# A change to a kernel

A Trainium2 kernel in Tile. Each change is traced through the code before it is run; then its result is given, and at the end why.

## The inputs

From the reference program:

~~~python
D_MODEL = 2048
BATCH = 1
SEQ = 256
DEPTH = 1
CHUNK = 64
Q_BLOCK = 128
EPS = 1e-6
ROPE_THETA = 10000.0
RET_HEADS = 8
RET_QK_DIM = 128
RET_V_DIM = 256
RET_QK_W = RET_HEADS * RET_QK_DIM
RET_V_W = RET_HEADS * RET_V_DIM
MLA_HEADS = 16
Q_LORA = 512
KV_LORA = 512
QK_NOPE = 128
QK_ROPE = 64
V_HEAD = 128
MLA_QK_DIM = QK_NOPE + QK_ROPE
MLA_V_W = MLA_HEADS * V_HEAD
D_FF = 4 * D_MODEL
IN_SPLITS = (RET_QK_W, RET_QK_W, RET_V_W, RET_V_W, Q_LORA, KV_LORA, QK_ROPE, D_MODEL, D_MODEL)
N_IN = sum(IN_SPLITS)
kernel_name = "hybrid_retention_mla_gated_encoder"
_drawn_inputs = setup_inputs
def setup_inputs(seed: int = 0) -> dict:
    key = jax.random.key(seed)
    ks = jax.random.split(key, 20)
    f32 = jnp.float32
    def nrm(k, shape, fan_in):
        return jax.random.normal(k, shape, f32) * (fan_in ** -0.5)
    def gain(k, shape):
        return 1.0 + 0.02 * jax.random.normal(k, shape, f32)
    x = jax.random.normal(ks[0], (BATCH, SEQ, D_MODEL), f32)
    start = jax.random.randint(ks[1], (BATCH, 1), 0, 4096, dtype=jnp.int32)
    positions = (start + jnp.arange(SEQ, dtype=jnp.int32)[None, :]).astype(jnp.int32)
    return {
        "x": x,
        "positions": positions,
        "norm_mix_g": gain(ks[2], (DEPTH, D_MODEL)),
        "w_in": nrm(ks[3], (DEPTH, D_MODEL, N_IN), D_MODEL),
        "ret_norm_g": gain(ks[4], (DEPTH, RET_V_W)),
        "w_ret_o": nrm(ks[5], (DEPTH, RET_V_W, D_MODEL), RET_V_W),
        "q_a_norm_g": gain(ks[6], (DEPTH, Q_LORA)),
        "w_q_b": nrm(ks[7], (DEPTH, Q_LORA, MLA_HEADS * MLA_QK_DIM), Q_LORA),
        "kv_a_norm_g": gain(ks[8], (DEPTH, KV_LORA)),
        "w_kv_b": nrm(ks[9], (DEPTH, KV_LORA, MLA_HEADS * (QK_NOPE + V_HEAD)), KV_LORA),
        "w_mla_o": nrm(ks[10], (DEPTH, MLA_V_W, D_MODEL), MLA_V_W),
        "w_out": nrm(ks[11], (DEPTH, D_MODEL, D_MODEL), D_MODEL),
        "norm_mlp_g": gain(ks[12], (DEPTH, D_MODEL)),
        "w_up": nrm(ks[13], (DEPTH, D_MODEL, D_FF), D_MODEL),
        "w_down": nrm(ks[14], (DEPTH, D_FF, D_MODEL), D_FF),
        "norm_f_g": gain(ks[15], (D_MODEL,)),
    }
def setup_inputs(seed=0):
    import zlib
    import numpy as np
    out = dict(_drawn_inputs(seed))
    spreads = {}
    factors = {'norm_mix_g': 3.887,
     'ret_norm_g': 22.912,
     'q_a_norm_g': 24.533,
     'kv_a_norm_g': 26.908,
     'norm_mlp_g': 12.366,
     'norm_f_g': 20.905}
    for name, (base, spread) in spreads.items():
        noise = np.random.default_rng([zlib.crc32(name.encode()), seed]).standard_normal(out[name].shape)
        drawn = base * np.exp(spread * noise) if base else spread * noise
        out[name] = __import__('jax').numpy.asarray(drawn.astype(out[name].dtype))
    for name, factor in factors.items():
        out[name] = (out[name] * factor).astype(out[name].dtype)
    return out
~~~

## The kernel

This version passes the check below. Parts that the changes do not touch are left out, as marked.

~~~python
import itertools
import math
from contextlib import ExitStack
import numpy as np
import concourse.bass as bass
import concourse.bacc as bacc
import concourse.tile as tile
from concourse import mybir
from concourse._compat import with_exitstack
from concourse.bass_utils import run_bass_kernel_spmd
F32 = mybir.dt.float32
F32R = mybir.dt.float32r
BF16 = mybir.dt.bfloat16
I32 = mybir.dt.int32
AF = mybir.ActivationFunctionType
ALU = mybir.AluOpType
P = 128
S = 256
D = 2048
KT = D // P
LORA = 512
LT = LORA // P
RH = 8
MH = 16
CHUNK = 64
DFF = 8192
FT = DFF // P
SU = 3
SJ = KT // 2
ST = SU * 1024 // P
EARLY, LATE = 6, 2
AHEAD = 4
PAIRED = 6
MAKE = 9, 2 * EARLY + 18
SUMS = (4, 7, 10), (0, 1, 2)
MANUAL = {getattr(mybir.EngineType, n) for n in ('Activation', 'DVE', 'PE', 'SP', 'Pool')}
SSF = 68
DP = FT // 2
KP = KT // 2
# ... lines 40 to 50 stand in the diff
EPS = 1e-6
QK_SCALE = float(192.0 ** -0.5)
LOWEST = -3.4e38
WARM = 8
MASKED = -3.0e38
MAGIC = 12582912.0
INV_2PI = float(np.float32(1.0 / (2.0 * math.pi)))
C1 = 6.25
C2 = 17.0 / 512.0
C3 = float(np.float32(2.0 * math.pi - C1 - C2))
PI_F = 3.1415925
V_MIX, V_RET, V_QA, V_KV, V_MLP, V_INV = 0, 16, 32, 36, 40, 56
N_VEC = 60
FIRSTS = 6
XN = (9, 13)
ANGLES = (0,) * 6 + (2,) * 8 + (0, 0)
FILL = 1, 1, 1, 1, 1, 1, 1, 1
LEAD = S + FIRSTS * P
C_ID, C_MASK = 0, 128
N_CONST = 512
def _consts():
    c = np.zeros((P, N_CONST), np.float32)
    c[:, C_ID : C_ID + P] = np.eye(P)
    p = np.arange(P)
    own = np.where(p[None, :] // CHUNK <= p[:, None] // CHUNK, 0.0, MASKED)
    c[:, C_MASK : C_MASK + 128] = own
    c[:, C_MASK + 256 : C_MASK + 384] = own
    return c
def _rope_cols():
    c = np.zeros((P, 4), np.float32)
    p = np.arange(P)
    inv64 = (10000.0 ** (-np.arange(64, dtype=np.float64) / 64)).astype(np.float32)
    inv32 = (10000.0 ** (-np.arange(32, dtype=np.float64) / 32)).astype(np.float32)
    c[:, 0] = np.tile(inv64, 2)
    c[:, 1] = np.tile(inv32, 4)
    c[:, 2] = np.where(p < 64, 1.0, -1.0)
    c[:, 3] = np.where(p % 64 < 32, 1.0, -1.0)
    return c
def _decay():
    lg = np.log(1.0 - 2.0 ** (-5.0 - np.arange(RH)))[None, :, None, None]
    m = np.arange(P)[:, None, None, None]
    n = np.arange(P)[None, None, None, :]
    diag = np.where(
        n // CHUNK < m // CHUNK, 0.0, np.exp(lg * np.abs(n - m))
    )
    diag = np.where(n // CHUNK > m // CHUNK, np.exp(lg * (n - m)), diag)
    off = np.exp(lg * (n + P - m))
    d = np.concatenate([diag, off], axis=2) * 128.0 ** -0.5
    return np.ascontiguousarray(d.reshape(P, RH, 256).astype(np.float32))
@with_exitstack
def block_kernel(ctx: ExitStack, tc: tile.TileContext, A):
    nc = tc.nc
    V, SC, G, PE = nc.vector, nc.scalar, nc.gpsimd, nc.tensor
    act = ctx.enter_context(tc.tile_pool(name="act", bufs=6))
    wp = ctx.enter_context(tc.tile_pool(name="wp", bufs=3))
    cp = ctx.enter_context(tc.tile_pool(name="cp", bufs=1))
    pmm = ctx.enter_context(tc.tile_pool(name="pmm", bufs=4, space=bass.MemoryType.PSUM))
    pat = ctx.enter_context(tc.tile_pool(name="pat", bufs=4, space=bass.MemoryType.PSUM))
    def big(name, dt=F32, shape=(P, KT, S)):
        return act.tile(list(shape), dt, tag="act16", name=name)
    class Pair:
        def __init__(self, name):
            self.t = [big(f"{name}{i}", F32R, (P, KT // 2, 2, S)) for i in range(2)]
        def both(self, k):
            return self.t[k // 8][:, k % 8].rearrange("p j n -> p (j n)")
        def hi(self, k, sl=slice(None)):
            return self.t[k // 8][:, k % 8, 0, sl]
        def lo(self, k, sl=slice(None)):
            return self.t[k // 8][:, k % 8, 1, sl]
        def span(self, k, n):
            b = self.t[k // 8][:, k % 8 : k % 8 + n]
            return b[:, :, 0], b[:, :, 1]
    class Lora:
        def __init__(self, t):
            self.t = t
        def both(self, k):
            return self.t[:, k].rearrange("p j n -> p (j n)")
        def hi(self, k, sl=slice(None)):
            return self.t[:, k, 0, sl]
        def lo(self, k, sl=slice(None)):
# ... lines 131 to 134 left out
        return pat.tile([P, 512], F32, tag="at", name=name)
# ... lines 136 to 138 left out
        dt, bufs = (F32, 5) if kind == "raw" else (F32R, 4)
        return wp.tile(shape, dt, tag=kind, bufs=bufs, name=f"{kind}{uid[0]}")
    def weights(src, shape, into=None):
        raw = wtile("raw", shape)
# ... lines 143 to 160 left out
    def t_unit(out, src, x):
        ws = [weights(src[:, half * HK : (half + 1) * HK], [P, HK, P]) for half in range(2)]
        for half, w in enumerate(ws):
            t_pass1(out, w, x, half * HK, HK, half == 0)
        for half, w in enumerate(ws):
# ... lines 166 to 175 left out
    def n_unit(outs, src, x, k0, nk, start, stop):
        for kh in range(0, nk, 2):
            w = weights(src[:, kh : kh + 2], [P, 2, 512])
            first, last = start and kh == 0, stop and kh == nk - 2
            for t, out in enumerate(outs):
                n_tile(out, w, x, t, k0 + kh, 2, first, last)
# ... lines 182 to 189 left out
    def combine(pair, j, o, pool=None):
        n = o.shape[1]
        if pool:
            x, q = (
                pool.tile([P, n, 2, 2, P], F32, tag=f"mix{i}", bufs=1, name=f"mix{i}{uid[0]}_{j}") for i in range(2)
# ... lines 195 to 197 left out
            x, q = wtile("raw", [P, n, 2, 2, P]), wtile("raw", [P, n, 4, P])
# ... lines 199 to 212 left out
    class Combos:
# ... lines 214 to 217 left out
        def make(self, c):
            if c % 2 == 0:
                self.t.append(big(f"{self.name}{c // 2}", F32R, (P, KT // 4, 2, 4, P)))
# ... lines 221 to 228 left out
    slot = [0]
    env = {}
    def rings(pool, more, sraw, forms, big=None):
        slot[0] = -1
# ... lines 233 to 246 left out
    class Step:
# ... lines 248 to 253 left out
            self.rb = wtile("raw", [P, 2, 512])
# ... lines 255 to 257 left out
                self.ra = wtile("raw", [P, 2, 512])
# ... lines 259 to 262 left out
        def prep(self, part):
            if part == 0:
                V.tensor_tensor(
                    out=self.fa, in0=self.rb[:, 1:].to_broadcast([P, 2, 512]), in1=self.ra, op=ALU.add
                )
                self.middle()
            r = (self.ra, self.fa, self.fb, self.rb[:, :1])[part]
            hi, lo = pair([P, r.shape[1], 512])
            split(hi, lo, r)
            self.ws[part] = hi, lo
            if part == 0:
                V.tensor_tensor(out=self.fb[:, 0], in0=self.fa[:, 0], in1=self.ra[:, 1], op=ALU.add)
                V.tensor_tensor(out=self.fb[:, 1], in0=self.fb[:, 0], in1=self.rb[:, 0], op=ALU.add)
        def middle(self):
            pass
        def mm(self, part):
# ... lines 279 to 283 left out
            first, last = self.j == 0, self.j == SJ - 1
            for f, i, o in PRODUCTS:
                if i == part:
                    ah, al = self.x.get(f, self.j)
                    q = self.qs[f]
                    PE.matmul(q, ah, hi[:, o], start=first, stop=False)
# ... lines 290 to 294 left out
    class Banks:
# ... lines 296 to 312 left out
    class Tokens:
        def __init__(self, pair, j, sets):
            self.pair, self.j, self.sets = pair, j, sets
# ... lines 316 to 318 left out
        mix = prep = cut = load
# ... lines 320 to 322 left out
        def get(self, f):
            if f in Combos.RAW:
                return self.block(*Combos.RAW[f])
            c = self.sets[self.j]
            return c[:, 0, Combos.FORM[f]], c[:, 1, Combos.FORM[f]]
    class Eight:
        def __init__(self, banks, src, h, into=None):
            self.banks, self.src, self.h, self.into, self.raw, self.ws = banks, src, h, into, {}, {}
        def load(self, part):
            if part == self.h.direct:
                self.h.load()
            self.raw[part] = wtile("raw", [P, 2, 512])
            nc.sync.dma_start(self.raw[part], self.src[:, 1:3] if part else self.src[:, 0::3])
        def prep(self, part):
            if part == 0:
                self.h.prep()
            if self.into:
                if part == 0:
                    self.over = big(f"over{uid[0]}", F32R, (P, 2, 2, 2, 512))
                hi, lo = self.over[:, part, 0], self.over[:, part, 1]
            else:
                hi, lo = pair([P, 2, 512])
            split(hi, lo, self.raw.pop(part))
            self.ws[part] = hi, lo
        def add(self, part, t, c):
            hi, lo = self.ws[part]
            i = c if part else 1 - c
            self.banks.add(ROLE[t, c], self.h.block(part, t), (hi[:, i], lo[:, i]))
        def mm(self, part):
            for t in range(2):
                for c in range(2):
                    self.add(part, t, c)
            self.ws.pop(part)
            self.after(part)
        def after(self, part):
            pass
    class Seven(Step):
        def __init__(self, banks, src, h, n, end=None):
            super().__init__(None, src, None, n, None, end)
            self.banks, self.h = banks, h
        def load(self, part):
            if part == 0:
                self.h.load()
            super().load(part)
        def prep(self, part):
            if part == 0:
                self.h.mix()
                self.h.prep()
            super().prep(part)
        def middle(self):
            self.h.cut()
# ... lines 374 to 385 left out
        banks.rest = {(0, 0): q5, (0, 1): e, (1, 0): f, (1, 1): t3}
# ... lines 387 to 394 left out
    later = []
    def soon(n):
        for entry in list(later):
            entry[0] -= 1
            if entry[0] < 0:
                later.remove(entry)
                entry[1]()
    def stream(parts, after):
        loaded = prepped = 0
        for n, (it, h) in enumerate(parts):
# ... lines 405 to 408 left out
            while prepped < min(len(parts), n + ahead + 1):
                parts[prepped][0].prep(parts[prepped][1])
# ... lines 411 to 414 left out
    def product(parts, name, src, x, sets, tmp, at, done, order):
        count = sum(isinstance(p, Seven) for p, h in parts if h == 0)
        for half in range(len(at)):
            banks = Banks(name, half, KP, len(at[half]))
            def end(banks=banks, half=half):
                sums = partial(banks, tmp)
                late = max(at[half]) > KP - 3
                later.extend([d if late else 2 * d + 1, lambda: next(sums)] for d in range(2))
            def last(part, banks=banks, half=half):
                if part:
                    for t in range(2):
                        for c in range(2):
                            later.append([2 * t + c, lambda t=t, c=c: done(banks, t, c, 2 * half + c)])
            s = list(range(len(sets)))[: len(at[half])]
            n = [j for j in order if j not in s]
            for m in range(KP):
                if m in at[half]:
                    j = s.pop(0)
                    st = Seven(banks, src[half, j], Tokens(x, j, sets), count, end if m == max(at[half]) else None)
                    parts += [(st, h) for h in range(4)]
                    count += 1
                else:
                    j = n.pop(0)
                    st = Eight(banks, src[half, j], Tokens(x, j, sets))
# ... lines 439 to 508 left out
    firsts = [(mmps if j < 4 else atps)(f"first{j}") for j in range(FIRSTS)]
# ... lines 510 to 512 left out
    def angles():
        V.tensor_copy(posf, posi)
        yield
        for j, (ang, kk) in enumerate(turned):
# ... lines 517 to 530 left out
    with tc.manual_schedule(engines=MANUAL):
        rows, turning = [], angles()
        def fetch(k):
            t = lead0[:, N_VEC:] if k == 0 else wtile("raw", [P, LEAD])
            d = N_VEC + k * LEAD
            cuts = {0: (-N_VEC, S, S + 3 * P, LEAD), 1: (0, S + 3 * P, LEAD)}.get(k, (0, LEAD))
            for c0, c1 in zip(cuts, cuts[1:]):
                o = N_VEC if k == 0 else 0
                nc.sync.dma_start((lead0 if k == 0 else t)[:, o + c0 : o + c1], A["lead"][:, d + c0 : d + c1])
            rows.append(t)
# ... lines 541 to 546 left out
        for k in range(KT):
            if k > 1:
                fetch(k)
            if k == 4:
                nc.sync.dma_start(posi, A["positions"].partition_broadcast(P))
            elif k == 10:
                nc.sync.dma_start(con, A["con"])
            if k in XN:
                r = XN.index(k)
                nc.sync.dma_start(xn[:, r], A["x"][r * P : (r + 1) * P])
# ... lines 557 to 572 left out
            for _ in range(ANGLES[k]):
                next(turning, None)
# ... lines 575 to 593 left out
    def table(j):
# ... lines 595 to 605 left out
        tabs.append((cos, sin))
# ... lines 607 to 623 left out
    class Turned:
        def __init__(self, u):
            self.u, self.raw, self.ws = u, {}, {}
        def load(self, part):
            self.raw[part] = wtile("raw", [P, HK, P])
            nc.sync.dma_start(self.raw[part], A["w_rqk"][self.u][:, part * HK : (part + 1) * HK])
        def prep(self, part):
            hi, lo = pair([P, HK, P])
            split(hi, lo, self.raw.pop(part))
            self.ws[part] = hi, lo
        def mm(self, part):
# ... lines 635 to 639 left out
            if part:
# ... lines 641 to 644 left out
                if i:
                    later.append([1, lambda: rope(qk[:, :, h], vals.pop(h), *tabs[0], 64)])
    vals = {}
    rv = big("rv", shape=(P, 2, D))
    def tokens(out, act):
        def done(banks, t, c, col):
            o = out[:, t, col * 512 : (col + 1) * 512]
            V.tensor_tensor(out=o, in0=banks.q[ROLE[t, c]], in1=banks.rest[t, c], op=ALU.add)
            later.append([1, lambda: SC.activation(o, o, act, scale=rx[:, t : t + 1])])
        return done
    def run(parts, after=lambda n: None):
        with tc.manual_schedule(engines=MANUAL):
            stream(parts, after)
            while later:
                soon(0)
    def room(name, more, sraw, big=None):
        ctx = ExitStack()
        pool = ctx.enter_context(tc.tile_pool(name=name, bufs=1))
        tmp = pool.tile([P, 4, 512], F32, name=f"{name}sums")
# ... lines 664 to 666 left out
    sums = big("sumsa", shape=(P, 8, 512))
    tmp = sums[:, :4]
    rings(None, 2, False, sums[:, 4:].rearrange("p (a b) n -> p a b n", a=2), spare)
    xs = [xc[:, i] for i in range(3)]
    parts = [(t, h) for t in map(Turned, range(FIRSTS, 2 * RH)) for h in range(2)]
    product(parts, "rv", A["w_rv"], x, xs, tmp, SEVEN["rv"], tokens(rv, AF.Copy), range(KP))
# ... lines 673 to 675 left out
    def gates(banks, t, c, col):
# ... lines 677 to 680 left out
        later.append([1, lambda: SC.activation(o, o, AF.Silu, scale=rx[:, t : t + 1])])
    product(parts, "rg", A["w_rg_s"], x, xs, tmp, SEVEN["rg"], gates, range(KP))
    making = iter([])
    def after(n):
# ... lines 685 to 692 left out
        next(making, None)
# ... lines 694 to 698 left out
    def n_cols(name, src, x, c, between=()):
        pss = [mmps(f"{name}{c}{t}") for t in range(2)]
        todo = iter(between)
        for kq in range(4):
            n_unit(pss, src[4 * c + kq], x, 4 * kq, 4, kq == 0, kq == 3)
            fn = next(todo, None)
# ... lines 705 to 708 left out
    def lora_norm(s, parts):
# ... lines 710 to 715 left out
        for i, (t, c0, ps) in enumerate(parts):
# ... lines 717 to 745 left out
    def compress():
        for t in range(2):
            pkv.append([mmps(f"kv{t}"), mmps(f"kw{t}")])
        for k in range(0, KT, 2):
            for half in range(2):
                w = weights(A["w_ckv"][k // 2, half], [P, 2, 288])
# ... lines 752 to 761 left out
    def queries():
        pcq.extend(atps(f"cq{t}") for t in range(2))
        for k in range(0, KT, 2):
            w = weights(A["w_cq"][k // 2], [P, 2, 512])
# ... lines 766 to 770 left out
            else:
                next(making, None)
# ... lines 773 to 782 left out
    if True:
        preps, sds, ons = {}, {}, {}
        def ret_gates():
            for g in range(2, RH // 2):
                pss = [mmps(f"rg{g}{t}") for t in range(2)]
                for kq in range(4):
                    for kh in range(2):
                        src = A["w_rg"][4 * g - 8 + kq][:, 2 * kh : 2 * kh + 2]
# ... lines 791 to 797 left out
        def ret_prep(h):
# ... lines 799 to 806 left out
            nc.sync.dma_start(dec, A["dec"][:, h])
# ... lines 808 to 829 left out
            on = rp.tile([P, 2, S], F32, tag="on", bufs=3, name=f"on{h}")
# ... lines 831 to 860 left out
        for h in range(RH):
            next(gates, None)
# ... lines 863 to 867 left out
            for _ in range(FILL[h]):
                next(gates, None)
            ret_values(h)
        next(kvs)
        next(kvs)
        ret_out(RH - 2)
        next(kvs)
        next(kvs)
# ... lines 876 to 878 left out
    for _ in range(4):
        next(kvs)
# ... lines 881 to 894 left out
    xs.append(xd[:, 0])
    parts = product([], "gr", A["w_gret"], x, xs, tmp, SEVEN["gr"], tokens(m1, AF.Sigmoid), range(KP))
    def after(n):
# ... lines 898 to 904 left out
        if n >= gm_at + 1:
            next(turning, None)
    product(parts, "yr", A["w_ret_o"], ry, [yc[:, i] for i in range(yc.shape[1])], tmp, SEVEN["yr"], gated, range(KP))
    gm_at = len(parts)
    gm = cc = None
    product(
        parts, "gm", A["w_gmla"], x, xs, tmp, SEVEN["gm"], lambda *a: tokens(gm, AF.Sigmoid)(*a), range(KP)
# ... lines 912 to 917 left out
    with ExitStack() as mctx:
# ... lines 919 to 927 left out
        for j, b in enumerate(sides):
# ... lines 929 to 931 left out
        for j, b in enumerate(sides):
# ... lines 933 to 936 left out
        def mla_scores(h):
# ... lines 938 to 949 left out
            for j, sl in enumerate(parts):
# ... lines 951 to 954 left out
            for j, sl in enumerate(parts):
# ... lines 956 to 960 left out
            for j, sl in enumerate(parts):
# ... lines 962 to 987 left out
        def mla_projections(g):
            j0 = 2 * (g % 2)
            raw = rope_pool.tile([P, 2, S], F32, tag="val", bufs=2, name=f"raw{g}")
            for i, ps in lora_pair(A["w_qpe"][g // 2, :, j0 : j0 + 2], cq, g == 0):
                join(raw[:, i], ps)
                if i:
# ... lines 994 to 996 left out
                    for j, b in enumerate(sides):
# ... lines 998 to 1007 left out
            for jj in range(2):
                js = slice(2 * jj, 2 * jj + 2)
                qh = []
                for i, ps in lora_pair(A["w_qn"][g, :, js], cq, g == jj == 0):
# ... lines 1012 to 1016 left out
                    qh.append((q0[:, :P], qs))
                    yield
                for i, ps in lora_pair(A["w_kn"][g, :, js], ckv, g == jj == 0):
# ... lines 1020 to 1027 left out
            for kh in range(2):
                n_unit(pss, A["w_v"][g, :, 2 * kh : 2 * kh + 2], ckv, 2 * kh, 2, kh == 0, kh == 1)
# ... lines 1030 to 1036 left out
        mob = [Banks("mo", half, KP, n) for half, n in enumerate((0, 4))]
        def mla_out_begin():
            rings(None, 0, False, None)
            todo = itertools.chain(*(combine(my, 2 * i, msets[:, 2 * i : 2 * i + 2]) for i in range(2)))
            for j in range(6):
                d = Eight(mob[0], A["w_mla_o"][0, j], Tokens(my, j, None))
                for part in range(2):
                    d.load(part)
                    d.prep(part)
                    d.mm(part)
                    if 2 * j + part >= MADE:
                        next(todo, None)
# ... lines 1049 to 1055 left out
        def mla_attention(g):
            plan = {}
            slots = SLOTS[g == 3]
            for fn, when in zip((mla_scores, mla_turn, mla_values), slots):
                for i in range(4):
                    plan.setdefault(when[i], []).append((fn, 4 * g + i))
# ... lines 1062 to 1065 left out
        def interleave(a, b):
            for _ in a:
                next(b, None)
# ... lines 1069 to 1084 left out
    def mlp_turn(c, jj, d, ps=atps):
        kt = 4 * c + 2 * jj
        pT = transposed(f"ht{c}{jj}", hn, kt, ps)
        def cut():
            for j in range(2):
                g = vec[:, V_MLP + kt + j : V_MLP + kt + j + 1]
                split(hT.hi(kt + j), hT.lo(kt + j), pT[:, j * S : (j + 1) * S], scale=g)
        later.append([d, cut])
    def merge_turn(c, jj, ps):
        kt = 4 * c + 2 * jj
        pT = transposed(f"mt{c}{jj}", gm, kt, ps)
        later.append([1, lambda: split(*mg.span(kt, 2), pT.rearrange("p (j n) -> p j n", j=2))])
# ... lines 1097 to 1107 left out
    def at(n, fn):
        plan.setdefault(n, []).append(fn)
# ... lines 1110 to 1121 left out
    def summed(c, t, ps):
        h = entry(c, t)
        V.tensor_tensor(out=h, in0=ps, in1=h, op=ALU.add)
        later.append([0, lambda: SC.activation(ps, h, AF.Square, accum_out=ssh[:, t, c : c + 1])])
    class Chunk:
        def __init__(self, c, m, outs):
            self.c, self.m, self.outs = c, m, outs
        def load(self, part):
            self.raw = wtile("raw", [P, 2, 512])
            k = self.m % 2 * 2
            nc.sync.dma_start(self.raw, A["w_out"][4 * self.c + self.m // 2][:, k : k + 2])
        def prep(self, part):
            self.w = pair([P, 2, 512])
            split(*self.w, self.raw)
        def mm(self, part):
            c, m, outs = self.c, self.m, self.outs
            if m == 0:
                outs.extend(atps(f"wo{c}{t}") for t in range(2))
            for t in range(2):
                n_tile(outs[t], self.w, mg, t, 2 * m, 2, m == 0, m == 7)
            if m == 7:
                later.extend([t * (c == 0), lambda t=t: summed(c, t, outs[t])] for t in range(2))
    def over(banks):
        def fn(part):
            if part:
                for i, (t, c) in enumerate(((0, 0), (1, 0), (0, 1), (1, 1))):
                    later.append([i, lambda t=t, c=c: merged(banks, t, c)])
        return fn
    def in_pairs(banks, src, x, seq, used, then, over):
        count, steps = sum(k == 7 for k, _ in seq), 0
        for k, j in seq:
            h = Tokens(x, j, used)
            if k == 7:
                steps += 1
                def end():
                    sums = partial(banks, wsums)
                    later.extend([d, lambda: next(sums)] for d in range(2))
                    then()
                it = Seven(banks, src[j], h, steps - 1, end if steps == count else None)
                parts.extend((it, part) for part in range(4))
            else:
                it = Eight(banks, src[j], h)
                parts.extend((it, part) for part in range(2))
        if over:
            it.after = over
    def mo_half(half, seq):
        used = [msets[:, i] for i in range(4)]
        in_pairs(mob[half], A["w_mla_o"][half], my, seq, used, lambda: None, over(mob[half]))
# ... lines 1170 to 1175 left out
    def chunks(c):
        outs = []
        parts.extend((Chunk(c, m, outs), 0) for m in range(8))
# ... lines 1179 to 1182 left out
    def raised():
# ... lines 1184 to 1187 left out
        later.extend([2 + t, lambda t=t: fn(t)] for t in range(2))
    def ended(part):
        if part:
            for i, (c, t) in enumerate(((0, 0), (0, 1), (1, 0), (1, 1))):
                later.append([i, lambda t=t, c=c: summed(2 + c, t, wob.q[ROLE[t, c]])])
    seq = [(7 if j in FINAL else 8, j) for j in FORDER]
    used = {j: wsets[:, i] for i, j in enumerate(FINAL)}
    def final(seq, then):
        return in_pairs(wob, A["w_out_s"], mg, seq, used, raised, then)
# ... lines 1197 to 1200 left out
    at(base + 1, lambda: nc.sync.dma_start(hn, A["x"].rearrange("(t p) d -> p t d", p=P)))
    for i in range(4):
        at(base + 3 + i, lambda i=i: merge_turn(2 + i // 2, i % 2, atps))
    at(base + FSETS, lambda: makings.append(combine(mg, FINAL[0], wsets[:, :2])))
    for jj in range(2):
        at(mid + 9, lambda jj=jj: mlp_turn(0, jj, jj + 1))
    at(base + MAKE0, lambda: makings.append(hc.make(0)))
# ... lines 1208 to 1213 left out
    at(off + 2, lambda: makings.append(hc.make(1)))
# ... lines 1215 to 1220 left out
    hid = [
        hidd.tile([P, 2, S], F32, name=f"hid{i}") if i in WHOLE else hidd.tile([P, 2, 2, S], F32, name=f"hid{i}")
# ... lines 1223 to 1225 left out
    def store(pair, t):
        if pair in WHOLE:
# ... lines 1228 to 1234 left out
        later.append([1, rest])
# ... lines 1236 to 1243 left out
    class Unit:
        def __init__(self, i, order, between=None):
            self.i, self.order, self.between, self.raw, self.ws = i, order, between, {}, {}
        def load(self, part):
            self.raw[part] = wtile("raw", [P, HK, P])
            k = (part ^ self.order) * HK
            nc.sync.dma_start(self.raw[part], A["w_up"][self.i][:, k : k + HK])
        def prep(self, part):
            hi, lo = pair([P, HK, P])
            split(hi, lo, self.raw.pop(part))
            self.ws[part] = hi, lo
# ... lines 1255 to 1265 left out
        def evict(self):
# ... lines 1267 to 1272 left out
            V.tensor_tensor(out=u[:, n], in0=t[:, 0], in1=t[:, 1], op=ALU.add)
            def rest():
                for f in (AF.Relu, AF.Square):
                    SC.activation(u[:, n : n + 1], u[:, n : n + 1], f)
                if n:
                    store(pair, open_pairs.pop(pair))
            later.append([2, rest])
    turns = []
    def turn(u, jj):
        pT = atps(f"zt{u}{jj}")
        for j in range(2):
            kt = 2 * jj + j
            for t in range(2):
                o = j * S + t * P
                src = zo[:, 0, 2 * t + kt // 4, kt % 4 * P : kt % 4 * P + P]
                PE.transpose(pT[:, o : o + P], src, ident)
        square(4 * u + jj, pT)
    def step(u, j, qs):
        def end():
            sums = s_end(qs, zo[:, 0].rearrange("p (t c) n -> p t c n", t=2), zo[:, 1])
            next(sums)
            later.extend([d, lambda: next(sums)] for d in SUMS[u == SU - 1])
            turns.extend(lambda jj=jj: turn(u, jj) for jj in range(4))
        def between():
            if turns and j:
                turns.pop(0)()
        return Step(qs, A["w_up_s"][u, j], hc, j, between, end)
    def drain(n):
        def fn(part):
            for _ in range(n[part]):
                turns.pop(0)()
        return fn
    early = [Unit(i, 1) for i in range(EARLY)]
    parts += [(e, h) for h in range(2) for e in early]
    units = list(range(EARLY, FT - ST - LATE))
    slots = [(u, j, h) for u in range(SU) for j in range(SJ) for h in (1, 3)][:-1]
    whole = [t for t in slots if t[2] == 3]
    room = len(units) - len(whole)
    halves = [t for t in slots if t[2] == 1]
    if room >= 0:
        use = set(whole) | {halves[i * len(halves) // room] for i in range(room)}
    else:
        use = {t for t in whole if t[1] != PAIRED or t[0] >= -room}
    for u in range(SU):
        qs = {}
        for j in range(SJ):
            st = step(u, j, qs)
            for h in range(4):
                parts.append((st, h))
                if (u, j, h) in use:
                    un = Unit(units.pop(0), 0)
                    parts += [(un, 0), (un, 1)]
    assert not units
    for n, i in enumerate(range(FT - ST - LATE, FT - ST)):
        un = Unit(i, 0, drain(((0, 1), (1, 2))[n]))
        parts += [(un, 0), (un, 1)]
    down = len(parts)
    combs, sets = {}, {}
    ssf = cp.tile([P, 2, SSF], F32, name="ssf")
    rf = cp.tile([P, 2], F32, name="rf")
    class Hidden:
        def __init__(self, j):
            self.j = j
            self.direct = j not in WHOLE
        def load(self):
            if self.direct:
                self.t = hp.tile([P, 2, 2, S], F32R, tag="dd", bufs=5, name=f"dd{uid[0]}")
                nc.sync.dma_start(self.t.bitcast(F32), hid[self.j])
            else:
                self.raw = held(f"hl{uid[0]}")
                nc.sync.dma_start(self.raw, hid[self.j])
        def prep(self):
            if not self.direct:
                self.t = hp.tile([P, 2, 2, S], F32R, tag="ds", bufs=2, name=f"ds{uid[0]}")
                split(self.t[:, 0], self.t[:, 1], self.raw)
        def mix(self):
            self.q = None
            if self.j not in sets:
                if self.direct:
                    self.raw = held(f"hl{uid[0]}")
# ... lines 1353 to 1360 stand in the diff
                r = self.raw.rearrange("p k (t n) -> p (k t) n", t=2)
                V.tensor_tensor(
                    out=q[:, :2], in0=r[:, :1].to_broadcast([P, 2, P]), in1=r[:, 1:3], op=ALU.subtract
                )
                V.tensor_tensor(out=q[:, 2], in0=q[:, 1], in1=r[:, 1], op=ALU.subtract)
                V.tensor_tensor(out=q[:, 3], in0=q[:, 2], in1=r[:, 3], op=ALU.add)
        def cut(self):
            if self.q is not None:
                split(sets[self.j][:, 0], sets[self.j][:, 1], self.q)
        def block(self, k, t):
            ts = slice(t * P, (t + 1) * P)
            return self.t[:, 0, k, ts], self.t[:, 1, k, ts]
        def get(self, f):
            if f in Combos.RAW:
                return self.block(*Combos.RAW[f])
# ... lines 1376 to 1381 stand in the diff
        def narrow(self, t, c):
            last = mmps("dnlast")
            for q, cs in ((self.banks.q[ROLE[t, c]], slice(0, 256)), (last, slice(256, 512))):
                own = q is last
                for part, (hi, lo) in self.ws.items():
                    i = c if part else 1 - c
                    ah, al = self.h.block(part, t)
                    q = q[:, :256]
                    PE.matmul(q, ah, hi[:, i, cs], start=own and part == 0, stop=False)
                    PE.matmul(q, ah, lo[:, i, cs], start=False, stop=False)
                    PE.matmul(q, al, hi[:, i, cs], start=False, stop=part == 1)
            return last
    def residual(half, t, c):
        o = (2 * half + c) * 512
        return hn2[:, t, o : o + 512]
    def fold(half, t, c, p):
        h = residual(half, t, c)
        V.scalar_tensor_tensor(h, in0=p, scalar=rh2[:, t : t + 1], in1=h, op0=ALU.mult, op1=ALU.add)
    def finish(half, t, c, n, lo=0, hi=512):
        h = residual(half, t, c)[:, lo:hi]
        ps = both[half].q[ROLE[t, c]][:, lo:hi]
        V.scalar_tensor_tensor(h, in0=ps, scalar=rh2[:, t : t + 1], in1=h, op0=ALU.mult, op1=ALU.add)
        def square():
            o = gt[:, 1, c * 512 + lo : c * 512 + hi] if half else ps
            SC.activation(o, h, AF.Square, accum_out=ssf[:, t, n : n + 1])
        return square
    def scale(t, c):
        h = residual(0, t, c)
        V.tensor_tensor(out=h, in0=h, in1=gt[:, 0, c * 512 : (c + 1) * 512], op=ALU.mult)
    def placed(seven, at):
        s, n = list(seven), [j for j in (*range(ST // 2, DP), *range(ST // 2)) if j not in seven]
        return [(s if m in at else n).pop(0) for m in range(DP)]
    def sums(t, n):
        r = rf[:, t : t + 1]
        if n == 2:
            V.reduce_sum(r, ssf[:, t, :3], axis=mybir.AxisListType.X)
            V.tensor_scalar(r, r, 1.0 / D, EPS, op0=ALU.mult, op1=ALU.add)
            return
        V.scalar_tensor_tensor(r, in0=ssf[:, t, n : n + 1], scalar=1.0 / D, in1=r, op0=ALU.mult, op1=ALU.add)
        if n == 4:
            G.tensor_tensor(out=r, in0=r, in1=negh[:, :1], op=ALU.pow)
    def normalize(t, lo, hi, eng=nc.sync):
        r = rf[:, t : t + 1]
        o = hn2[:, t, lo:hi]
        if lo < 1024:
            SC.activation(o, o, AF.Copy, scale=r)
        else:
# ... lines 1429 to 1439 stand in the diff
        def end(banks=banks):
            sums = partial(banks, gt[:, 1].rearrange("p (i n) -> p i n", i=4))
# ... lines 1442 to 1449 stand in the diff
            elif half and m == 1:
                hooks[len(parts)] = len(FETCH)
            if m in at:
                st = Seven(banks, A["w_down"][half, j], Hidden(j), count, end if m == max(at) else None)
                parts += [(st, h) for h in range(4)]
                count += 1
            elif half and m >= DP - KEPT:
# ... lines 1457 to 1463 stand in the diff
        for fn in plan.pop(n, ()):
            fn()
        if makings and (n < off + 2 * EARLY or n % 2 == 0):
            if next(makings[0], makings) is makings:
                makings.pop(0)
        if n == off - 1:
            wctx.close()
            zd = zctx.enter_context(tc.tile_pool(name="zd", bufs=1))
            env["forms"] = big("forms", shape=(P, 4, 2, 512))
        if n == down - 8:
            zctx.close()
            hp = ctx.enter_context(tc.tile_pool(name="hp", bufs=1))
        if n == off + 3:
            keep = hidd.tile([P, 2, D], F32, name="hnkeep")
            SC.dma_start(keep, hn)
            zo = big("zo", shape=(P, 2, 4, 512))
        elif n - off in MAKE:
            makings.append(hc.make(2 + MAKE.index(n - off)))
        at = hooks.get(n, -1)
        if at == 0:
            hn2 = big("hn2", shape=(P, 2, D))
            gt = big("gt", shape=(P, 2, D))
        if 0 <= at < 4:
            t, part = at % 2, slice(at // 2 * 1024, at // 2 * 1024 + 1024)
            nc.sync.dma_start(hn2[:, t, part], keep[:, t, part])
        elif at == 4:
            nc.sync.dma_start(gt[:, 0], A["norm_f_g"].partition_broadcast(P))
        elif at == len(FETCH):
            for t in range(2):
                for c in range(2):
                    def one(t=t, c=c):
                        later.append([1, finish(0, t, c, c)])
                    later.append([2 * t + c, one])
                    later.append([6 + 2 * t + c, lambda t=t, c=c: scale(t, c)])
    zo = keep = hn2 = gt = hp = zd = None
    rings(zp, MORE, True, wforms)
    with tc.manual_schedule(engines=MANUAL):
        stream(parts, after)
        assert not later
        for t in range(2):
            for c in range(2):
                for d in kept:
                    if (t, c) == (1, 1) and d is kept[-1]:
                        tail = d.narrow(t, c)
                        continue
                    for part in range(2):
                        d.add(part, t, c)
                if c == 0:
                    finish(1, t, 0, 2)()
                    if t:
                        for i in range(2):
                            normalize(0, 512 * i + 1024, 512 * i + 1536)
                            normalize(0, 512 * i, 512 * i + 512)
                    sums(t, 2)
                else:
                    square = finish(1, t, 1, 3, 0, 256)
                    square()
                    square = finish(1, t, 1, 4, 256, 512)
                    if t:
                        h = residual(1, 1, 1)[:, 256:]
                        V.scalar_tensor_tensor(
                            h, in0=tail[:, :256], scalar=rh2[:, 1:], in1=h, op0=ALU.mult, op1=ALU.add
                        )
                    square()
                    sums(t, 3)
                    sums(t, 4)
        for lo, hi in ((1024, 1280), (0, 256), (1280, 2048), (256, 1024)):
            normalize(1, lo, hi, SC if lo < 1024 else nc.sync)
def _t_units(w):
    k, n = w.shape
    return np.ascontiguousarray(w.reshape(k // P, P, n // P, P).transpose(2, 1, 0, 3))
def _n_units(w):
    k, n = w.shape
    u = w.reshape(k // 512, 4, P, n // 512, 512).transpose(3, 0, 2, 1, 4)
    return np.ascontiguousarray(u.reshape(-1, P, 4, 512))
def _s_steps(w):
    k, n = w.shape
    b = w.reshape(k // 256, 2, P, n // 1024, 2, 512)
    q = np.stack([b[:, 0, :, :, 1], b[:, 1, :, :, 0], b[:, 1, :, :, 1], b[:, 0, :, :, 0]], axis=3)
    return np.ascontiguousarray(q.transpose(2, 0, 1, 3, 4))
def _cols(v):
    return np.asarray(v).reshape(-1, P).T
def kernel(x, positions, norm_mix_g, w_in, ret_norm_g, w_ret_o, q_a_norm_g, w_q_b,
           kv_a_norm_g, w_kv_b, w_mla_o, w_out, norm_mlp_g, w_up, w_down, norm_f_g):
# ... lines 1548 to 1560 left out
    ins = {
# ... lines 1562 to 1586 left out
        "w_down": _s_steps(np.asarray(w_down)[0]),
# ... lines 1588 to 1590 left out
    A = {
        n: nc.dram_tensor(n, a.shape, mybir.dt.from_np(a.dtype), kind="ExternalInput").ap()
        for n, a in ins.items()
    }
    A["out"] = nc.dram_tensor("out", (S, D), F32, kind="ExternalOutput").ap()
    with tile.TileContext(nc, schedule_with_timeline_sim=True) as tc:
        block_kernel(tc, A)
    res = run_bass_kernel_spmd(nc, [ins], core_ids=[0])
    return np.asarray(res.results[0]["out"]).reshape(1, S, D)
~~~

## The check

Each version is built for the chip and then run in the instruction-level simulator with its race detector on. The run must end, and the outputs must be finite and agree with the reference within bounds. A version can fail by a data race, a semaphore race, a deadlock, NaN or inf, wrong values, a read of memory that it has not written, or a refusal by the build. The simulator fills memory that was never written with NaN and refuses most reads of bytes that still belong to an earlier tile. Tile gives a tile its slot at its first write; tiles of one tag take their slots in the order in which the code first writes them, while other ready work may be reordered; a deadlock over slots is found when the kernel is built.

## Change 1, to the kernel above

~~~diff
--- before.py
+++ after.py
@@ -40,11 +40,12 @@
 XC = 2, 10
 EARLIES = 7, 15, 60
 SEVEN = {"rg": ((2, 4, 5),), "rv": ((2, 4, 5), (2, 4, 5)), "gr": ((1, 3, 5, 6), (2, 4, 5)), "yr": ((2, 4, 5), (2, 4, 5)), "gm": ((3, 5, 6), (2, 4, 5))}
-DS = (3, 6, 8, 11, 13, 16, 18, 20, 22, 24, 26), (3, 5, 7, 9, 11, 13, 15, 17, 19, 21, 23, 25, 27)
+DS = (3, 6, 8, 11, 13, 16, 18, 20, 22, 24, 26), (3, 5, 7, 9, 11, 13, 15, 17, 19, 21, 23, 25, 27, 28)
 MADE, MERGE, MORDER = 5, 1, ((8, 4), (8, 5), (7, 0), (8, 6), (7, 1), (7, 2), (7, 3), (8, 7))
 FINAL, FORDER, FSETS, HEAD, MAKE0 = (4, 5), (0, 1, 2, 3, 6, 4, 5, 7), 8, 3, 35
 WHOLE = (14, 17, 20, 23, 26, 30, 31, 8, 9, 10, 11)
-EVERY = 3
+BORDER = (28, 29, 30)
+ENDS = ((1, 5), (3, 7)), ((0, 2), (1, 3))
 FETCH = 3, 6, 10, 13, 16
 KEPT = 3
 MORE = 3
@@ -1353,8 +1354,8 @@
                     V.tensor_tensor(
                         out=self.raw, in0=self.t[:, 0].bitcast(F32), in1=self.t[:, 1].bitcast(F32), op=ALU.add
                     )
-                n = len(sets) % len(WHOLE)
-                if len(sets) < len(WHOLE) and n % 4 == 0:
+                n = len(sets)
+                if n % 4 == 0:
                     combs[n // 4] = big(f"comb{n // 4}", F32R, (P, 4, 2, 4, P))
                 sets[self.j] = combs[n // 4][:, n % 4]
                 self.q = q = held(f"dq{uid[0]}").rearrange("p k (t n) -> p (k t) n", t=2)
@@ -1376,6 +1377,13 @@
             i = {5: 0, 2: 1, 6: 2, 4: 3}[f]
             c = sets[self.j]
             return c[:, 0, i], c[:, 1, i]
+    class Sets(Eight):
+        def prep(self, part):
+            super().prep(part)
+            if part == 0:
+                self.h.mix()
+            else:
+                self.h.cut()
     class Kept(Eight):
         def mm(self, part):
             pass
@@ -1429,11 +1437,9 @@
             V.scalar_tensor_tensor(o, in0=o, scalar=r, in1=gt[:, 0, lo:hi], op0=ALU.mult, op1=ALU.mult)
         eng.dma_start(A["out"][t * P : (t + 1) * P, lo:hi], o)
     both = [Banks("dn", half, DP, len(at)) for half, at in enumerate(DS)]
-    extra = [j for j in range(DP) if j not in WHOLE][: len(DS[1]) - len(WHOLE)]
-    again = list(WHOLE)
-    for i, j in enumerate(extra):
-        again.insert(EVERY * (i + 1) - 1, j)
-    orders = placed(WHOLE, DS[0]), placed(again, DS[1])
+    first = placed(WHOLE, DS[0])
+    extra = [first[m] for m in BORDER]
+    orders = first, placed([*WHOLE, *extra], DS[1])
     hooks, kept, count = {}, [], 0
     for half, banks in enumerate(both):
         at = DS[half]
@@ -1442,8 +1448,9 @@
             def spread(t):
                 for c in range(2):
                     fold(banks.half, t, c, banks.rest[t, c])
-            later.extend([2 * d + 1, lambda: next(sums)] for d in range(2))
-            later.extend([2 * d + 5, lambda d=d: spread(d)] for d in range(2))
+            for (n, m), d in zip(ENDS[banks.half], range(2)):
+                later.append([n, lambda: next(sums)])
+                later.append([m, lambda d=d: spread(d)])
         for m, j in enumerate(orders[half]):
             if half == 0 and m in FETCH:
                 hooks[len(parts)] = FETCH.index(m)
@@ -1457,7 +1464,7 @@
                 kept.append(Kept(banks, A["w_down"][half, j], Hidden(j), m != DP - 2))
                 parts += [(kept[-1], h) for h in range(2)]
             else:
-                d = Eight(banks, A["w_down"][half, j], Hidden(j))
+                d = (Eight if half or m not in BORDER else Sets)(banks, A["w_down"][half, j], Hidden(j))
                 parts += [(d, h) for h in range(2)]
     def after(n):
         nonlocal zo, keep, hn2, gt, hp, zd
~~~

### Trace

1. The hunks in order.
   - Constants: `DS[1]` gains 28, going from 13 to 14 entries. `EVERY` goes. `BORDER = (28, 29, 30)` and `ENDS` come in.
   - `Hidden.mix`: `n = len(sets)` no longer wraps at `len(WHOLE)`, and `big(f"comb{n // 4}", ...)` now runs at every multiple of 4. It touches the tag "act16" of pool `act`, and `combs` and `sets`.
   - New class `Sets(Eight)`: calls `h.mix()` after part 0 and `h.cut()` after part 1.
   - `orders`: `extra` is now `first[28..30]`, appended after `WHOLE`.
   - `end()`: the delays come from `ENDS`. It touches `later`, `gt[:, 1]` and `banks.rest`.
   - Half 0, m in `BORDER`: `Sets` replaces `Eight`.

2. Orders. `DP` = 64 // 2 = 32, `ST` = 3 * 1024 // 128 = 24, `ST // 2` = 12. For `placed(WHOLE, DS[0])` the list `n` is 12, 13, 15, 16, 18, 19, 21, 22, 24, 25, 27, 28, 29, 0, 1, 2, 3, 4, 5, 6, 7, which is 21 entries, and 32 - 11 = 21. The non-seven positions are 0, 1, 2, 4, 5, 7, 9, 10, 12, 14, 15, 17, 19, 21, 23, 25, 27, 28, 29, 30, 31. Position 28 is the 18th, so `first[28..30]` = 4, 5, 6 and `extra` = [4, 5, 6].

3. Half 1 has 11 + 3 = 14 sevens for the 14 entries of `DS[1]`, and 18 others for 18 places. Neither `pop(0)` runs dry. The sevens are m = 3: 14, 5: 17, 7: 20, 9: 23, 11: 26, 13: 30, 15: 31, 17: 8, 19: 9, 21: 10, 23: 11, 25: 4, 27: 5, 28: 6. Is m = 28 also taken as kept? `m in at` is tested first, and the kept range begins at 32 - 3 = 29. The kept units are j = 2, 3, 7, none in `WHOLE`. This closes. Each j occurs once per half, so the sum over K stays complete.

4. Does `Sets.prep(0)` read `h.t` before it exists? For j = 4, `direct` is True, and `Eight.load` calls `self.h.load()` when `part == self.h.direct`, which is part 1. `mix` in part 0 therefore needs `load(1)` to have been called already. The load loop of `stream` is in lines left out. `AHEAD = 4` is consistent with loads running ahead of preps, but no printed line proves the distance. Where it does, Tile orders the DMA into `dd` before the add that reads `self.t[:, 0].bitcast(F32)`. `Hidden.raw` and `Eight.raw` belong to different objects, so `self.raw.pop(part)` is unaffected.

5. Which set is made when? In half 0 the last seven is at m = 26, so 11 sets exist before m = 28.
   - m = 28 (j = 4): n = 11, 11 % 4 = 3, set is `combs[2][:, 3]`. `comb2` was made at n = 8, so the index exists.
   - m = 29 (j = 5): n = 12, 12 % 4 = 0, a new tile `comb3` is requested, and the set is `combs[3][:, 0]`.
   - m = 30 (j = 6): n = 13, `combs[3][:, 1]`.
   
   In half 1, `if self.j not in sets` is false for all 14, and `self.q = None` keeps `cut` idle. The reads by `get` name regions written under the same j, so the indices are right.

6. Is there a slot for `comb3`? `comb` has shape (P, 4, 2, 4, P) F32R, i.e. 4096 elements, 16 KiB per partition, under "act16". The pool is `tc.tile_pool(name="act", bufs=6)`, so six live tiles at most. `comb3` is first written at `split(sets[self.j][:, 0], ...)` in `cut` at half 0, m = 29, part 1. The holders at that point:
   - `hn2`: created at hook 0 (m = 3 of half 0), written by DMA, read until `normalize` at the end.
   - `gt`: first filled at hook 4 (m = 16 of half 0), read by `normalize` at the end.
   - `comb0`: holds 14, 17, 20, 23, read last in half 1 at m = 9.
   - `comb1`: holds 26, 30, 31, 8, read last in half 1 at m = 17.
   - `comb2`: holds 9, 10, 11, 4, read last in half 1 at m = 25.
   - `forms`: see the next step.

7. Is `forms` still live? `env["forms"] = big("forms", shape=(P, 4, 2, 512))` runs at `n == off - 1`, right after `wctx.close()`. All of `after` is printed from there on, and nothing in it rebinds `env["forms"]`. Its 4 x [P, 2, 512] is the shape of two pairs of `self.fa` and `self.fb`, which `Step.prep` writes as [P, 2, 512]. Earlier, `rings` was given `sums[:, 4:]` viewed as 2 x [P, 2, 512] for products with `Seven`. It was given None in `mla_out_begin`, which issues only `Eight`.

8. The lines binding `fa` and `fb` are left out, but that pattern puts them in `forms`. `Seven.prep` calls `super().prep(part)`, so `Seven` writes them in the down product too. The last use is then half 1, m = 28, after the requested `comb3`. `forms` is the sixth live tile, and `comb3` is a seventh.

9. Could an earlier tile give way? `comb0` is the first to be released, after the products of half 1, m = 9. Those need `prep` of the later weights, and on the splitting engine those preps stand behind the split into `comb3`. `tc.manual_schedule(engines=MANUAL)` covers Activation, DVE, PE, SP and Pool. The wait for a slot would thus stand in front of the instructions that release one. With ScalarE and VectorE held to the written order by `tc.manual_schedule`, nothing behind can overtake. This is a cycle over slots, which the build finds.

10. How did the earlier code keep to six? It had `len(sets) < len(WHOLE)` in the condition and `n = len(sets) % len(WHOLE)`. Its two extra sets went into `combs[0][:, 0]` and `combs[0][:, 1]`, and `comb3` never existed. Its two `over` tiles (m = 29 and 31 with `into` true) came late in half 1, when combs are done. The count of six agrees with that code.

11. `ENDS`. Half 0 gives sums at 1 and 3 and spreads at 5 and 7, the values of the old formulas. Half 1 gives sums at 0 and 1 and spreads at 2 and 3. Both `next(sums)` calls precede both spreads, and Tile tracks the data. After m = 28 part 3 come six kept parts, so a count of 3 is spent before `assert not later`. This closes.

12. Ranking. The slot for `comb3` comes first, at build time, and holds on every schedule if `fa`/`fb` live in `forms`. The load-before-mix order of step 4 is only an open question. The forecast is a deadlock over the slots of "act16". The remaining doubt is the left-out binding of `fa` and `fb`.

Verdict before the run: it deadlocks (chance of passing: 22 in 100).

### Result

The version deadlocked.

~~~text
DeadlockException: Deadlock detected!
Tile comb3_12909 (needed by I-12938, InstTensorCopy from kernel.py::473) is waiting for a slot of tag 'act16' of pool 'act' (bufs=6); all of that tag's slots are held by comb0_11704, comb1_12177, comb2_12590, forms_8267, gt_11801, hn2_11800.
Tile raw1340_13022 (needed by I-13023, InstDMACopy from kernel.py::336) is waiting for a slot of tag 'raw' of pool 'wp' (bufs=5); all of that tag's slots are held by raw1329_12901, raw1330_12932, raw1331_12952, raw1334_12980, raw1337_13000.
If the tiles on a line above must be live at the same time, raise bufs= for their tag or give some of them another tag.
  line 1603, in kernel: with tile.TileContext(nc, schedule_with_timeline_sim=True) as tc:
~~~

## Trying a fix

Steps 6 to 9 hold: comb3_12909 is the seventh tile, while comb0_11704, comb1_12177, comb2_12590, forms_8267, gt_11801 and hn2_11800 fill bufs=6. The raw1340_13022 line is likely its backlog. The repair must fit fourteen sets into twelve places, overwriting only dead ones.

~~~diff
--- before.py
+++ after.py
@@ -1355,6 +1355,6 @@
                         out=self.raw, in0=self.t[:, 0].bitcast(F32), in1=self.t[:, 1].bitcast(F32), op=ALU.add
                     )
-                n = len(sets)
-                if n % 4 == 0:
+                n = len(sets) % 12
+                if n // 4 not in combs:
                     combs[n // 4] = big(f"comb{n // 4}", F32R, (P, 4, 2, 4, P))
                 sets[self.j] = combs[n // 4][:, n % 4]
@@ -1465,5 +1465,5 @@
                 parts += [(kept[-1], h) for h in range(2)]
             else:
-                d = (Eight if half or m not in BORDER else Sets)(banks, A["w_down"][half, j], Hidden(j))
+                d = (Eight if half or m != BORDER[0] else Sets)(banks, A["w_down"][half, j], Hidden(j))
                 parts += [(d, h) for h in range(2)]
     def after(n):
~~~

Set 4 takes the twelfth place at the border. Sets 5 and 6 are made by `Seven.prep` at m = 27 and 28 of half 1, over sets 14 and 17, last read at m = 3 and 5. No `comb3` arises. `comb1` and `comb2` end at m = 17 and 25, leaving two slots for the `over` tiles at 29 and 31. Two adjacent mixes through the unprinted `held`, and the accuracy of fourteen sevens, remain the risks. Chance of passing: 77 in 100.

The patched version passed the check.

The pass confirms that three comb tiles, with `comb0` reused, fit the six slots beside the other tiles of the tag; the patched version was not run on a chip. The patch cures the fault for the check and gives up making sets 5 and 6 at the border. "The repair must fit fourteen sets into twelve places" is too strong: the message itself offers more `bufs` or another tag. The backlog reading of the `raw` line stays a guess. Nor do the printed lines demand the reuse: the second hunk alone would put the first write of `comb3` at m = 27 of half 1, after the last read of `comb0` at m = 9. The first hunk alone would write sets 5 and 6 over sets 14 and 17 before half 1 reads those. Both are readings of the code; neither hunk ran alone.

## Why change 1 failed

A tile requested under a full tag needs a holder whose release does not stand behind that tile's own first write; the message shows the full tag, and the order that step 9 reads from `tc.manual_schedule` puts the release of `comb0` behind the split into `comb3`. Before the change, `len(sets) % len(WHOLE)` sent the extra sets into `comb0` over sets already read, and `len(sets) < len(WHOLE)` kept any fourth comb tile from being requested.

On a chip. The build stops while the instructions are being ordered, so no program exists and nothing reaches a chip.

The trace in hindsight. The forecast of a deadlock was right. Step 6 decided it by listing the holders, and step 9 added why `comb0` cannot give way.

Steps 7 and 8 rested on left-out lines for where `fa` and `fb` live; the message settles only that `forms` still holds a slot. The claim that `mla_out_begin` issues only `Eight` also has left-out lines behind it. Step 4's doubt, whether `load(1)` precedes `mix`, is settled by the message for m = 28 and 29: `mix` requests `comb3` only after it has read `self.t` for j = 4 and then for j = 5, and `self.t` exists only once `load(1)` has run. The patched version keeps `Sets` at m = 28, with j = 4 and `direct` True, and its pass agrees.

To carry over. When a change adds a tile, makes one earlier or removes a wrap on its index, list the live tiles of its tag at its first write. If they take all of the tag's slots, check that one of them is released by instructions that do not stand behind that write.
